# A change to a kernel

A Trainium2 kernel in raw Bass. Each change is traced through the code before it is run; then its result is given, and at the end why.

## The inputs

From the reference program:

~~~python
D_MODEL = 1024
BATCH = 1
SEQ = 256
DEPTH = 1
GRID_W = 64
CTX_LEN = 256
CHUNK = 128
RET_HEADS = 4
RET_DK = 128
RET_DV = 128
ML_HEADS = 4
ML_DH = 128
RET_W = RET_HEADS * RET_DK
RET_VW = RET_HEADS * RET_DV
ML_W = ML_HEADS * ML_DH
N_ML_GATES = 4 * ML_HEADS
FFN_HIDDEN = -((-8 * D_MODEL) // (3 * 256)) * 256
ROPE_BASE = 10000.0
EPS = 1e-6
IN_WIDTHS = (RET_W, RET_W, RET_VW, RET_VW, ML_W, ML_W, ML_W, ML_W, N_ML_GATES, D_MODEL, D_MODEL)
IN_COLS = sum(IN_WIDTHS)
DEPTH_2 = 2
NORM_EPS = 1e-6
NEG_INF = -1e30
A_HEADS = 8
A_KV_HEADS = 2
A_HEAD_DIM = 64
WINDOW = 128
A_BLOCK = 128
B_WIDTH = 512
B_GROUPS = 4
B_CHUNK = 128
C_HEADS = 8
C_Q_LORA = 384
C_KV_LORA = 256
C_NOPE = 64
C_ROPE = 32
C_V = 64
C_BLOCK = 128
D_WIDTH = 512
D_CONV = 3
N_EXPERTS = 16
EXPERT_FF = 1024
EC_FACTOR = 2
A_Q_W = A_HEADS * A_HEAD_DIM
A_KV_W = A_KV_HEADS * A_HEAD_DIM
EVEN_CTX_COLS = 2 * A_KV_W
EVEN_IN = EVEN_CTX_COLS + A_Q_W + 2 * B_WIDTH
EVEN_OUT = A_Q_W + B_WIDTH
def setup_inputs(seed=0):
    out = dict(first_inputs(seed))
    for name, value in second_inputs(seed + 1).items():
        if name != "x":
            out[name + "_2"] = value
    return out
def setup_inputs(seed=0):
    import zlib
    import numpy as np
    out = dict(_drawn_inputs(seed))
    spreads = {}
    factors = {'norm1_gain': 4.389,
     'norm2_gain': 7.098,
     'mod_b_2': 3.621,
     'norm2_g_2': 3.657,
     'ev_sink_2': 8.0,
     'ev_sgu_norm_g_2': 5.561,
     'ev_sgu_b_2': 2.891,
     'od_q_norm_g_2': 8.0,
     'od_w_uq_2': 2.916,
     'od_kv_norm_g_2': 8.0}
    for name, (base, spread) in spreads.items():
        noise = np.random.default_rng([zlib.crc32(name.encode()), seed]).standard_normal(out[name].shape)
        drawn = base * np.exp(spread * noise) if base else spread * noise
        out[name] = jnp.asarray(drawn.astype(out[name].dtype))
    for name, factor in factors.items():
        out[name] = (out[name] * factor).astype(out[name].dtype)
    return out
~~~

## The kernel

This version passes the check below. Parts that the changes do not touch are left out, as marked.

~~~python
from contextlib import ExitStack
import concourse.bass as bass
import numpy as np
from concourse import mybir
F32 = mybir.dt.float32
ACT = mybir.ActivationFunctionType
ALU = mybir.AluOpType
AX = mybir.AxisListType.X
P = 128
D = 1024
KD = D // P
N = 256
# ... lines 13 to 17 left out
EARLY, SLOTS = 6, 7
E = 16
CAP = 32
SPREAD = 12
FF = 1024
# ... lines 23 to 26 left out
C_ID, C_LE, C_GE, C_ONE, C_SWAP, C_SEL, C_IOTA, C_PICK, C_RT, C_END = 0, 128, 256, 384, 512, 640, 644, 676, 680, 714
R_TS, R_ST, R_T1, R_TR, R_COS, R_SIN, R_SF, R_SB, R_END = 0, 256, 512, 768, 1024, 1280, 1536, 1538, 1540
# ... lines 29 to 35 left out
def rope_table(per_head, heads):
    half = per_head // 2
# ... lines 38 to 43 left out
    assert cos.shape[0] == half
    return (np.tile(np.concatenate([cos, cos]), (heads, 1)),
            np.tile(np.concatenate([-sin, sin]), (heads, 1)))
def swap_matrix(size, per_head, start=0):
    m = np.zeros((P, P), np.float32)
    half = per_head // 2
    for i in range(start, size):
        o = (i - start) % per_head
        m[i + half if o < half else i - half, i] = 1.0
    return m
def shape_constants():
# ... lines 55 to 58 left out
    c[:, C_LE:C_LE + P] = le
    c[:, C_GE:C_GE + P] = le.T
    c[:, C_ONE:C_ONE + P] = 1.0
# ... lines 62 to 76 left out
    r[:, R_COS:R_COS + N], r[:, R_SIN:R_SIN + N] = rope_table(P, 1)
# ... lines 78 to 93 left out
def k_major(w, c0, width):
    k = w.shape[0] // P
# ... lines 96 to 100 left out
def weight_blocks(w):
# ... lines 102 to 143 left out
    turns = [(0, j) for j in range(4)]
    for e in range(1, E):
        turns += [(e, j) for j in range(4)] + [(e - 1, 4), (e - 1, 5)]
    turns += [(E - 1, 4), (E - 1, 5)]
    out += [(f"x0_{6 * e + j}", None, None) for e, j in turns]
# ... lines 149 to 158 left out
    out += [(f"x1_{6 * e + j}", None, None) for e, j in turns]
    return out
def expert_blocks(w):
    parts = []
    for a in (w["exp_w1_2"], w["exp_w3_2"], w["exp_w2_2"]):
        parts.append(a.reshape(DEPTH2, E, 2, 4, P, FF).transpose(0, 1, 2, 4, 3, 5).reshape(DEPTH2, E, 2, P, 4 * FF))
    return np.stack(parts, axis=2).reshape(DEPTH2, E, 6, P, 4 * FF)
def vector_columns(w):
    out = np.zeros((P, V_END), np.float32)
    for at, name in ((V_BADA, "b_ada"), (V_BM, "mod_b_2"), (V_N1, "norm1_gain"), (V_N2, "norm2_gain"),
# ... lines 169 to 172 left out
        out[:, at:at + rows.shape[0]] = rows.T
# ... lines 174 to 190 left out
def laid_out(w):
    out = {"vectors": vector_columns(w), "gates": gate_columns(w), "experts": expert_blocks(w)}
# ... lines 193 to 200 left out
    widths = [(name, width, 0 if a is None else a.shape[1]) for name, width, a in named_blocks]
    return {name: np.ascontiguousarray(a) for name, a in out.items()}, widths
class Jobs:
    def __init__(self, banks, filled, drained):
        self.banks, self.filled, self.drained = banks, filled, drained
        self.place, self.turns = {}, [0] * 8
        self.next_bank, self.next_late = 0, 4
    def new(self, job, late=False):
        assert job not in self.place, job
# ... lines 210 to 213 left out
        self.turns[b] += 1
        self.place[job] = (b, self.turns[b])
        return self.turns[b]
    def at(self, job):
        return self.place[job]
    def bank(self, job):
        return self.banks[:, self.at(job)[0], :]
    def is_free(self, job):
        b, turn = self.at(job)
        return self.drained[b], turn - 1
    def fills(self, job):
        return self.filled[self.at(job)[0]], 1
    def is_filled(self, job):
        b, turn = self.at(job)
        return self.filled[b], turn
    def is_drained(self, job):
        b, turn = self.at(job)
# ... lines 231 to 233 left out
        self.jobs, self.own, self.flag = jobs, own, flag
# ... lines 235 to 246 left out
def two_blocks(nc, t, widths, out):
    with ExitStack() as ctx:
        def sb(name, cols):
            return ctx.enter_context(nc.sbuf_tensor(name, [P, cols], F32))
        semaphores = {}
        def flag(name):
            if name not in semaphores:
                semaphores[name] = ctx.enter_context(nc.semaphore(name))
            return semaphores[name]
        ring = ctx.enter_context(nc.sbuf_tensor("ring", [P, SLOTS, 4096], F32))
# ... lines 257 to 260 left out
        const = sb("const", C_END)
        phase = sb("phase", R_END)
# ... lines 263 to 271 left out
        router_w = ctx.enter_context(nc.sbuf_tensor("router_w", [P, KD, 32], F32))
        banks = ctx.enter_context(nc.psum_tensor("banks", [P, 8, 512], F32))
        def carve(at, *shape):
            n = int(np.prod(shape))
            assert at + n <= 16384, (at, shape)
            v = arena[:, at:at + n]
            if len(shape) == 1:
                return v
            names = "abcd"[:len(shape)]
            return v.rearrange(f"p ({' '.join(names)}) -> p {' '.join(names)}",
                               **dict(zip(names[1:], shape[1:])))
        ident = const[:, C_ID:C_ID + P]
        tri_le, tri_ge = const[:, C_LE:C_LE + P], const[:, C_GE:C_GE + P]
        ones = const[:, C_ONE:C_ONE + P]
        swap128 = const[:, C_SWAP:C_SWAP + P]
        iota = const[:, C_IOTA:C_IOTA + CAP]
# ... lines 288 to 366 left out
        def late_work(l, e):
# ... lines 368 to 371 left out
            at = {(g, n): 4 * g + 5 + n if g < 2 else (13, 13, 14, 14)[n]
                  for g in range(3) for n in range(4)}
            sums = [("cb", s, g, n) for g, n in at if at[g, n] == e for s in streams]
# ... lines 375 to 379 left out
        def spread_at(l, place, e):
            rounds = (0, 1)[:2 - l]
            return {"widened_0": [(e - 2, 0)] if e >= E - 2 else [],
                    "widened_1": [(e - 2, n0) for n0 in rounds[1:]] if e == E - 1 else [],
                    "halved": [(e - 1, n0) for n0 in rounds[1:]] if e in (E - 3, E - 1) else [],
                    "turned": [(E - 2, 0)] if e == E - 1 else []}[place]
        logit = carve(14336, 64)
        affp = carve(14464, TC, 48)
        aw = carve(14560, N)
        mk = carve(14816, N)
        no = carve(15072, N)
        router_part = [carve(15360, N), carve(15616, N)]
        counted = carve(15872, N)
        shifted_w = sil_c[:].rearrange("p k n -> p (k n)").rearrange("p (s k e) -> p s k e", s=2, e=E)
        bias_part, router_bias = (gcols[:].rearrange("p a n -> p (a n)")[:, 32 * i:32 * i + 32] for i in range(2))
        rws = [phase[:, 1024 + P * l:1024 + P * l + P].rearrange("p (k e) -> p k e", e=E) for l in range(DEPTH2)]
        blocks, at = [], 0
        for name, width, cols in widths:
            src = t["weights"][at:at + P * cols].rearrange("(p n) -> p n", p=P) if cols else None
            blocks.append((name, cols, src))
            at += P * cols
# ... lines 401 to 414 stand in the diff
                s = n % (EARLY if index[name] < index["ekv"] else SLOTS)
                n += 1
                before[name], holder[s] = holder[s], name
            place[name] = s
            turns[s] += name not in LAST_BLOCKS
            landed[name] = 16 * turns[s]
        last_job = {}
        MOD_STREAMS = {f"{l}{b}": ns for l, members, ns in (
            ("a", range(4, 12), 1), ("c", range(4, 12), 1), ("c", range(4), 2), ("b", range(12), 2)) for b in members}
        mod_order = list(MOD_STREAMS)
# ... lines 425 to 431 stand in the diff
            expert_steps += [(e, 1), (e, 2), (e - 1, 5), (e, 3), (e, 4), (e - 1, 6), (e - 1, 7)]
        expert_steps[-1:] = [(E - 1, 5), (E - 2, 7), (E - 1, 6), (E - 1, 7)]
        def expert_at(l, e, step):
            return XJ * E * l + expert_steps.index((e, step)) + 1
        def turned_home(l, e):
            return carve(3072 * (2 - l), 512) if e == E - 1 else x_gT
        def arrives(name):
            return arrived[place[name]], landed[name]
        def slot(name, width):
            return ring[:, place[name], 0:4096 // width * width].rearrange("p (k n) -> p k n", n=width)
        def scattered(name):
            if name[1] == "0":
                return [carve(12288, 2048), flat(sel_of[1]), flat(sel_of[3])]
            return [carve(10240, 2048), carve(13312, 1024), phase[:, 0:1024]]
        def expert_rows(name):
            s = place[name]
# ... lines 448 to 459 stand in the diff
        def columns(a, n):
            return a.unsqueeze(2).broadcast_to((a.shape[0], a.shape[1], n))
        def over(a, n):
            return a.unsqueeze(1).broadcast_to((a.shape[0], n, a.shape[1]))
        block = ctx.enter_context(nc.Block())
        EVEN_TILES = [(s, j, c) for s in range(2) for j in range(4) for c in range(TC)]
        ODD_TILES = [(0, j, c) for j in range(4) for c in range(TC)]
        PV_BEHIND = 3
        CONV_AT = {0: ("ohh", 0), 2: ("ohh", 1)}
        MODL = {"a": 0, "b": 1, "c": 2}
        @block.tensor
        def _(eng):
            mm = nc.tensor.matmul
            def used(name, job):
# ... lines 474 to 480 stand in the diff
                for at, src in pieces:
                    k = src.shape[0]
                    m = src.shape[1]
                    ins = nc.tensor.transpose(o[0:m, at:at + k], src, ident[0:k, 0:k])
                return ins
            def mod_rows(l, b):
                eng.wait_ge(*arrives(f"{l}{b}"))
                w = slot(f"{l}{b}", 512)
                job = f"mod_{l}{b}"
                if jobs.new(job) > 1:
                    eng.wait_ge(*jobs.is_free(job))
                o = jobs.bank(job)
                for r in range(2):
                    for g in range(4):
                        k = 4 * r + g
                        ins = mm(o[32 * g:32 * g + 32, :], sil_c[:, k, :], w[:, k, :],
                                 start=(r == 0), stop=(r == 1), skip_group_check=True)
                ins.then_inc(*jobs.fills(job))
                used(f"{l}{b}", job)
            def mod_cols(l, b):
# ... lines 501 to 505 left out
                for c in range(4):
                    ins = mm(o[:, 2 * c:2 * c + 2], modrow[:, P * c:P * c + P], const[:, C_SEL:C_SEL + 2],
# ... lines 508 to 518 left out
            def sil_row(v):
                for half in range(2):
                    job = f"sil{v}{half}"
# ... lines 522 to 524 left out
                    for k in range(4):
                        ins = mm(o[:, P * k:P * k + P], sil_c[:, 4 * half + k, v:v + 1].broadcast_to((P, P)), ident,
                                 start=True, stop=True)
                    ins.then_inc(*jobs.fills(job))
            def sum_squares(tag, s):
# ... lines 530 to 532 left out
                for k in range(KD):
# ... lines 534 to 536 left out
                    ins = mm(o[:, 0:N], ones, hT[:, s, k, :], start=(k == 0), stop=(k == KD - 1))
# ... lines 538 to 541 left out
            def project(pieces, first=()):
                for j, (dst, terms) in enumerate(pieces):
                    for i, (a, b) in enumerate(terms):
# ... lines 545 to 547 left out
                        ins = mm(dst, a, b, start=(i == 0), stop=(i == len(terms) - 1))
# ... lines 549 to 561 left out
            def first_gates():
                eng.wait_ge(flag("gate_weights_in"), 16)
                for s in (1, 0):
# ... lines 565 to 569 left out
                    for r in range(2):
                        for g in range(4):
                            k = 2 * g + r
                            ins = mm(o[32 * g:32 * g + 32, 0:N], mg_w[:, k, :], hT[:, s, k, :],
                                     start=(r == 0), stop=(r == 1), skip_group_check=True)
                    ins.then_inc(*jobs.fills(f"gate_parts{s}"))
                for s in (1, 0):
# ... lines 577 to 579 left out
                    mm(jobs.bank(f"gates{s}")[:, 0:N], mg_spread, mg_part[s],
                       start=True, stop=True).then_inc(*jobs.fills(f"gates{s}"))
            for n in ("rk", "rv", "mk", "mv"):
# ... lines 583 to 593 left out
                if n == "rv":
# ... lines 595 to 606 left out
                    mm(o[:, 0:64], mc[0:64, :].broadcast_to((64, P)), ident[0:64, 0:64], start=True, stop=True).then_inc(*jobs.fills("mc_rep"))
# ... lines 608 to 688 left out
            def ml_scores(h):
                for d in range(2):
# ... lines 691 to 695 left out
                    mm(o[:, 0:N], ident[0:64, r:r + 1].broadcast_to((64, P)), row_c[0:64, :],
# ... lines 697 to 804 left out
            def even_q(j, s):
                o = jobs.bank(f"e_q{j}")
                w = slot("eq", 512)
                for k in range(KD):
                    for half in range(2):
                        ins = mm(o[64 * half:64 * half + 64, N * s:N * s + N],
                                 w[:, k, 64 * (j + 4 * half):64 * (j + 4 * half) + 64],
                                 hT[:, s, k, :], start=(k == 0), stop=(k == KD - 1), skip_group_check=True)
# ... lines 813 to 836 left out
            def attention(tag, tiles, p, pT, scores, values):
                T = len(tiles)
                for i in range(T + PV_BEHIND):
                    if i < T:
# ... lines 841 to 845 left out
                        for y in range(2):
                            job = f"{tag}_s{i}{y}"
                            a, b = scores(s, c, j, y)
                            mm(jobs.bank(job)[:, 0:b.shape[-1]], a, b, start=True, stop=True).then_inc(*jobs.fills(job))
# ... lines 850 to 859 left out
                    if i >= PV_BEHIND:
# ... lines 861 to 869 left out
                        for q in range(kc):
                            for y in range(2):
                                mm(o[64 * y:64 * y + 64, P * c:P * c + P], values(s, q, j, y), pT[n % 2][:, y, q, :],
                                   start=(q == 0), stop=(q == kc - 1), skip_group_check=True)
                        eng.wait_ge(flag(f"reciprocal_{tag}"), n + 1)
                        for y in range(2):
                            ins = mm(o[64 * y:64 * y + 64, N + P * c:N + P * c + P],
                                     att[:, n % 4, y:y + 1].broadcast_to((P, 64)), ident,
                                     start=True, stop=True, skip_group_check=True)
# ... lines 879 to 922 left out
            def routing_bias(l, streams):
# ... lines 924 to 928 left out
                mm(jobs.bank(job)[:, 0:m], ones, bias_part[:, 0:m], start=True, stop=True).then_inc(*jobs.fills(job))
# ... lines 930 to 934 left out
            def routing_round(l, streams, a):
                for s in streams:
# ... lines 937 to 942 left out
                    for j in range(2):
                        mm(o[32 * j:32 * j + 32, 0:N], router_w[:, 2 * a + j, :], (xT, cT)[s][:, 2 * a + j, :],
                           start=(a == 0), stop=(a == 3), skip_group_check=True)
                    for j in range(2):
                        ins = mm(o[64 + 32 * j:96 + 32 * j, 0:N], ones[:, 0:32], hT[:, s, 2 * a + j, :],
                                 start=(a == 0), stop=(a == 3), skip_group_check=True)
# ... lines 949 to 963 left out
            for b in range(2):
                eng.wait_ge(*arrives(f"eo{b}"))
                w = slot(f"eo{b}", 512)
                for a in range(4):
# ... lines 968 to 972 left out
                    for i, k in enumerate(order):
# ... lines 974 to 979 left out
                        ins = mm(o[:, :], w[:, k, P * a:P * a + P], e_cat[:, k, :], start=(i == 0), stop=(i == 7))
# ... lines 981 to 988 left out
            def routed(l, streams):
                job = f"rt{l}"
                o = jobs.bank(job)
                for s in streams:
                    eng.wait_ge(*jobs.is_drained(f"rl{l}{s}"))
                    for c in range(TC):
                        n = 17 * (2 * s + c)
                        ins = mm(o[:, n:n + 17], router_part[s][:, P * c:P * c + P],
                                 const[:, C_RT + 17 * s:C_RT + 17 * s + 17], start=True, stop=True)
                ins.then_inc(*jobs.fills(job))
                half = (3, 1)[l]
                token_tiles = [(s, c, a) for s in streams for c in range(TC) for a in range(2)]
                for s, c, a in token_tiles[:half]:
# ... lines 1002 to 1007 left out
                if jobs.new(f"at{l}") > 1:
                    eng.wait_ge(*jobs.is_free(f"at{l}"))
                turn(f"at{l}", [(P * c, affp[:, c, :]) for c in range(TC)]).then_inc(*jobs.fills(f"at{l}"))
                for s, c, a in token_tiles[half:]:
# ... lines 1012 to 1057 left out
            def combine_spread(l, G, e, rounds):
# ... lines 1059 to 1062 left out
                for n0 in rounds:
# ... lines 1064 to 1068 left out
                    for j in range(2):
                        for s, n in members:
                            q, at = divmod(P * (2 * n + j), FF // G)
                            r = CAP * (len(streams) * q + s)
                            ins = mm(jobs.bank(f"cl{l}{s}{e}{n}")[:, N * j:N * j + N],
                                     spread_y(l, e)[r:r + CAP, at:at + P], spread_gates(e)[r:r + CAP, :],
                                     start=True, stop=True, skip_group_check=True)
                            if j == 1:
                                ins.then_inc(*jobs.fills(f"cl{l}{s}{e}{n}"))
            def experts(l, G):
                M = P // G
                W = FF // G
                streams = ((0, 1), (0,))[l]
                for b in range(4):
                    eng.wait_ge(drained[b], jobs.turns[b])
                for s in streams:
                    eng.wait_ge(*jobs.is_drained(f"gq{l}{s}00"))
                def blocks_of(e, which):
                    for half in range(2):
                        j = 2 * which + half
                        name = f"x{l}_{6 * e + j}"
                        if name not in LAST_BLOCKS:
                            eng.wait_ge(*arrives(name))
                        yield half, expert_rows(name)
                def widened(e, which):
                    xc = x_slots(l)[:, e]
                    if e > 0 and which == 0:
                        eng.wait_ge(flag("expert_silu"), E * l + e)
                    for half, w in blocks_of(e, which):
                        if e + which == 0 and half == 1:
                            for s in streams:
# ... lines 1100 to 1108 stand in the diff
                                eng.wait_ge(flag("y_by_act"), E * l + e - 1)
                                eng.wait_ge(flag("y_by_dve"), E * l + e - 1)
                            filler(banks[:, 2 + which, N:2 * N], 5)
                def gated_turned(e):
                    eng.wait_ge(flag("expert_gated"), E * l + e + 1)
                    for j in range(W // P):
                        ins = nc.tensor.transpose(banks[:, 2, P * j:P * j + P], x_g[:, P * j:P * j + P], ident)
                    ins.then_inc(flag("experts_pe"), 1)
                def late(e):
                    for kind, s, *rest in late_work(l, e):
                        if kind == "GT":
                            gate_rows_turned(l, s, *rest)
                        elif kind == "gq":
                            gather_four(l, s, *rest)
                        else:
                            combine(l, s, *rest, late=True)
                def narrowed(e):
                    eng.wait_ge(flag("expert_gatedT"), E * l + e + 1)
                    if e > 0:
                        eng.wait_ge(flag("y_by_act"), E * l + e)
                        eng.wait_ge(flag("y_by_dve"), E * l + e)
                    gT = turned_home(l, e)[:, 0:W].rearrange("p (j q m) -> p j q m", q=G, m=M)
                    for last, n0 in spread_at(l, "turned", e):
                        combine_spread(l, G, last, (n0,))
                    for half, w in blocks_of(e, 2):
                        if e == E - 2 and half == 1:
                            gated_turned(E - 1)
                        if half == 1:
                            for last, n0 in spread_at(l, "halved", e):
                                combine_spread(l, G, last, (n0,))
                        for k in range(4):
                            kk = 4 * half + k
                            if e == E - 1 and half == 1:
                                eng.wait_ge(flag(f"last_rows_{l}{k}"), 16)
                            for q in range(G):
                                ins = mm(banks[M * q:M * q + M, 3, 0:W], gT[:, kk % (W // P), kk // (W // P), :],
                                         w[k][:, W * q:W * q + W], start=(kk == 0), stop=(kk == 7),
                                         skip_group_check=True)
                        ins.then_inc(flag("experts_pe"), 1)
                        if l == 1 and e >= E - 3 and (e < E - 1 or half == 0):
                            filler(banks[:, 0 if (e, half) == (E - 2, 1) else 2, N:2 * N], 5 if e < E - 1 else 3)
# ... lines 1150 to 1170 left out
            experts(0, 2)
# ... lines 1172 to 1178 left out
            for s in (1, 0):
# ... lines 1180 to 1186 left out
                for r in range(2):
                    for g in range(4):
                        ins = mm(o[32 * g:32 * g + 32, N * s:N * s + N], w[:, 4 * r + g, 256:288], hT[:, s, 4 * r + g, :],
                                 start=(r == 0), stop=(r == 1), skip_group_check=True)
# ... lines 1191 to 1204 left out
            project([(o[:, :], [(ones, o_sq[:, j, :]) for j in range(2)])]).then_inc(*jobs.fills("ss_kv"))
            eng.wait_ge(flag("odd_consts_in"), 16)
            eng.wait_ge(*jobs.is_drained("okr_parts"))
            for n, at, width in (("okr", M_SUM, 512), ("osk", M_SUM + 32, N)):
                if jobs.new(n) > 1:
                    eng.wait_ge(*jobs.is_free(n))
                mm(jobs.bank(n)[64:96, 0:width], phase[:, at:at + 32], o_kr_parts[:, 0:width],
# ... lines 1212 to 1221 left out
            project([(o[:, 0:N], [(ones, sq3[:, j, :]) for j in range(3)])]).then_inc(*jobs.fills("ss_q"))
# ... lines 1223 to 1226 left out
            for a in range(4):
# ... lines 1228 to 1231 left out
                for j in range(2):
                    for z in range(2):
                        h = 2 * a + z
                        ins = mm(o[64 * z:64 * z + 64, :], w[:, j, P * h:P * h + 64], o_ckv[:, j, :],
                                 start=(j == 0), stop=(j == 1), skip_group_check=True)
# ... lines 1237 to 1257 left out
            for a in range(4):
# ... lines 1259 to 1262 left out
                mm(o[0:96, :], phase[0:96, M_SWAP:M_SWAP + 96], o_q[0:96, 2 * a:2 * a + 2, :],
# ... lines 1264 to 1298 left out
            experts(1, 4)
            sum_squares("out", 0)
        @block.sync
        def _(eng):
            def load(name):
                _, cols, src = blocks[index[name]]
                if name[0] == "x":
                    l, i = name[1:].split("_")
                    cols, src = 4096, t["experts"][int(l), int(i) // 6, int(i) % 6]
                s = place[name]
                if name in LAST_BLOCKS:
                    for k, rows in enumerate(expert_rows(name)):
                        eng.dma_start(rows, src[:, FF * k:FF * k + FF]).then_inc(flag(f"last_rows_{l}{k}"), 16)
                elif s == SLOTS + 2:
                    at = 0
                    for home in scattered(name):
                        n = home.shape[1]
                        eng.dma_start(home, src[:, at:at + n]).then_inc(arrived[s], 16)
                        at += n
                elif s == SLOTS + 1:
                    eng.dma_start(flat(cT[:]), src[:, 0:2048]).then_inc(arrived[s], 16)
                    eng.dma_start(flat(hT[:, 1]), src[:, 2048:4096]).then_inc(arrived[s], 16)
                elif s == SLOTS:
                    eng.dma_start(carve(4096, 4096), src).then_inc(arrived[s], 16)
                else:
                    eng.dma_start(ring[:, s, 0:cols], src).then_inc(arrived[s], 16)
            def load_rows(name, ks):
# ... lines 1326 to 1332 stand in the diff
                    if place[name] == EARLY:
                        eng.wait_ge(flag("mods_summed"), len(mod_order))
                elif gone in mod_order:
                    eng.wait_ge(flag("mods_summed"), mod_order.index(gone) + 1)
                elif gone[0] == "x":
                    l, i = gone[1:].split("_")
                    done = (1, 2, 3, 4, 6, 7)[int(i) % 6]
                    eng.wait_ge(flag("experts_pe"), expert_at(int(l), int(i) // 6, done))
                else:
                    eng.wait_ge(*jobs.is_filled(last_job[gone]))
            eng.dma_start(const[:], t["const_all"]).then_inc(flag("consts_in"), 16)
            eng.dma_start(vec[:], t["vectors"]).then_inc(flag("vectors_in"), 16)
            eng.dma_start(flat(cT[:]), t["ctx"]).then_inc(flag("ctx_in"), 16)
            eng.dma_start(flat(xT[:]), t["x"]).then_inc(flag("x_in"), 16)
            names = [name for name, _, _ in blocks]
            for name in names[:5]:
                load(name)
            eng.dma_start(phase[:], t["const_ret"]).then_inc(flag("ret_consts_in"), 16)
            eng.dma_start(carve(G0 + 2944, 384), t["gates"]).then_inc(flag("gate_weights_in"), 16)
            for name in names[5:]:
                if name in beside:
                    continue
                if before[name] == "m_up":
                    eng.wait_ge(*jobs.is_filled(last_job["m_up"]))
                    eng.dma_start(flat(cT[:]), t["ctx_2"]).then_inc(flag("ctx2_in"), 16)
                    eng.dma_start(phase[:, 0:M_END], t["const_even"]).then_inc(flag("even_consts_in"), 16)
                    eng.dma_start(e_gain, t["sgu_gain"].broadcast_to((P, 512))).then_inc(flag("gain_in"), 16)
                    eng.dma_start(flat(e_ws), t["sgu_w"]).then_inc(flag("ws_in"), 16)
                    eng.dma_start(phase[:, 1024:1024 + P * DEPTH2], t["router"]).then_inc(flag("router_in"), 16)
                if name == "x0_0":
                    eng.wait_ge(*jobs.is_filled("eu3"))
                    eng.dma_start(flat(e_bias), t["sgu_bias"].broadcast_to((P, 512))).then_inc(flag("bias_in"), 16)
                if name == "ock":
                    eng.wait_ge(flag("att_out_even"), 1)
                    eng.dma_start(phase[:, 0:M_END], t["const_odd"]).then_inc(flag("odd_consts_in"), 16)
                if before[name] == "eo0":
# ... lines 1369 to 1374 stand in the diff
                    load_rows("x1_2", (0, 1, 2))
                    eng.wait_ge(flag("conv"), 1)
                    load("x1_9")
                release(name)
                if before[name] == "oo1":
                    load("x1_8")
                load(name)
                if before[name] == "oo1":
                    eng.wait_ge(*jobs.is_filled("rl10"))
                    load_rows("x1_2", (3,))
                if before[name] == "eo1":
# ... lines 1386 to 1391 stand in the diff
                              flat(xT[:, 4 * a:4 * a + 4, :])).then_inc(flag("out_written"), 16)
            eng.wait_ge(flag("out_written"), 32)
        def shift_of(L, which, c, k):
            return mod[:, L, KD * which + k, c:c + 1]
        x_junk = carve(15648, P)
        @block.scalar
        def _(eng):
            act = Lane(jobs, flag("act_done"), flag)
            A = nc.scalar.activation
            def mod_copy(l, b):
                eng.wait_ge(*jobs.is_filled(f"mod_{l}{b}"))
                o = jobs.bank(f"mod_{l}{b}")
                A(modrow, o[:, :], ACT.Copy).then_inc(*act.frees(f"mod_{l}{b}"))
            def squares(s, src, residuals=None, chunks=None):
                eng.wait_ge(*act.last)
                for a in range(4):
                    for job in (residuals[a] if residuals else ()):
                        eng.wait_ge(*jobs.is_drained(job))
                    if chunks:
                        eng.wait_ge(flag(chunks), 2 * a + 2)
                    A(hT[:, s, 2 * a:2 * a + 2], src[:, 2 * a:2 * a + 2], ACT.Square).then_inc(*act.raises("squares"))
# ... lines 1413 to 1417 left out
            def affine(s, L, c, which, hname):
                for k in range(0, KD, 2):
                    A(hT[:, s, k, :], hT[:, s, k, :], ACT.Identity, scale=gainA[:, s, k:k + 1],
                      bias=shift_of(L, which, c, k)).then_inc(*act.raises(hname))
            def scale_shift(tag, s, L, c, which, hname):
                for a in range(4):
                    eng.wait_ge(flag(f"{tag}_divided{s}"), a + 1)
                    A(hT[:, s, 2 * a, :], hT[:, s, 2 * a, :], ACT.Identity, scale=gainA[:, s, 2 * a:2 * a + 1],
                      bias=shift_of(L, which, c, 2 * a)).then_inc(*act.raises(hname))
# ... lines 1427 to 1444 left out
            def log_sigmoid_part(dst, x, flagged):
# ... lines 1446 to 1450 left out
                A(dst, dst, ACT.Ln, bias=ones[0:dst.shape[0], 0:1]).then_inc(*act.raises(flagged))
# ... lines 1452 to 1468 left out
            for n, dst in (("rk", rkT), ("rv", rv), ("mk", mkT), ("mv", mv)):
# ... lines 1470 to 1478 left out
                for c in range(TC):
# ... lines 1480 to 1484 left out
                    if n[1] == "k":
                        A(flat(dst[:, 2 * c:2 * c + 2, :]), o[:, :], ACT.Copy, scale=HD_SCALE).then_inc(*act.frees(job))
# ... lines 1487 to 1492 left out
            for h in range(HEADS):
                A(decay[:, h, 0:N], phase[:, R_TS:R_TS + N], ACT.Exp, scale=lg[:, h:h + 1]).then_inc(*act.steps())
                ins = A(decay[:, h, N:2 * N], phase[:, R_ST:R_ST + N], ACT.Exp, scale=lg[:, 4 + h:5 + h])
# ... lines 1496 to 1498 left out
            for n, dst in (("rq", rqT), ("mq", mqT)):
                for c in range(TC):
# ... lines 1501 to 1505 left out
                    A(flat(dst[:, 2 * c:2 * c + 2, :]), o[:, :], ACT.Copy).then_inc(*act.frees(f"x_{n}{c}"))
# ... lines 1507 to 1514 left out
            def ret_decays(h):
# ... lines 1516 to 1519 left out
                for d in range(2):
                    eng.wait_ge(*act.last)
                    A(q_ret[:, h % 2, d, :], phase[:, (R_T1, R_TR)[d]:(R_T1, R_TR)[d] + N], ACT.Exp,
                               scale=lg[:, 4 * d + h:4 * d + h + 1]).then_inc(*act.raises("ret_decay"))
            def gate_copy(h):
                job = f"bg{h // 2}{h % 2}"
                eng.wait_ge(*jobs.is_filled(job))
                A(flat(sig_r[:, 2 * h:2 * h + 2, :]), jobs.bank(job)[:, :], ACT.Copy).then_inc(*act.frees(job))
# ... lines 1528 to 1567 left out
            A(flat(sig_r), flat(sig_r), ACT.Sigmoid).then_inc(*act.raises("sig_r"))
            for b in (2, 3):
                for a in range(2):
# ... lines 1571 to 1573 left out
                    A(flat(sig_m[:, n:n + 2, :]), o[:, :], ACT.Sigmoid).then_inc(*act.frees(f"bg{b}{a}"))
            for m in range(2):
                for a in range(2):
                    eng.wait_ge(*jobs.is_filled(f"yT{m}{a}"))
                    o = jobs.bank(f"yT{m}{a}")
                    A(flat(yT[:, 4 * m + 2 * a:4 * m + 2 * a + 2, :]), o[:, :], ACT.Copy).then_inc(*act.frees(f"yT{m}{a}"))
# ... lines 1580 to 1596 left out
            def attention(tag, tiles, p, pT, scale, with_sink):
                T = len(tiles)
                for i in range(T + 2):
# ... lines 1600 to 1624 left out
                    if tag == "oa" and i in CONV_AT:
# ... lines 1626 to 1628 left out
                        A(flat(o_hh[:, 2 * a:2 * a + 2, :]), o[:, :], ACT.Copy).then_inc(*act.frees(f"{n}{a}"))
# ... lines 1630 to 1697 left out
            def experts(l, G):
                W = FF // G
                streams = ((0, 1), (0,))[l]
                def turned_by_act(e):
                    eng.wait_ge(flag("experts_pe"), expert_at(l, e, 5))
                    A(turned_home(l, e)[:, 0:W], banks[:, 2, 0:W], ACT.Copy).then_inc(flag("expert_gatedT"), 1)
                def y_by_act(e):
# ... lines 1705 to 1709 left out
                    if e >= SPREAD:
                        A(spread_y(l, e)[0:64, 0:W], banks[0:64, 3, 0:W], ACT.Copy).then_inc(flag("y_by_act"), 1)
                        return
                    for q in range(G // 2):
                        ins = A(y_of(l, 0, g)[CAP * i:CAP * i + CAP, W * q:W * q + W],
                                banks[P // G * q:P // G * q + CAP, 3, 0:W], ACT.Copy)
                    if G == 2:
                        ins = A(y_of(l, 1, g)[CAP * i:CAP * i + CAP, 0:W], banks[32:64, 3, 0:W], ACT.Copy)
                    ins.then_inc(flag("y_by_act"), 1)
                for e in range(E):
# ... lines 1720 to 1722 left out
                    A(x_sil[:, 0:W], banks[:, 0, 0:W], ACT.Silu).then_inc(flag("expert_silu"), 1)
# ... lines 1724 to 1728 left out
                    if e == SPREAD:
                        for s in streams:
                            eng.wait_ge(*jobs.is_drained(f"GT{l}{s}2"))
                        for last in range(SPREAD, E):
                            at = CAP * (last - SPREAD)
                            for r in range(4):
                                ins = A(spread_gates(last)[CAP * r:CAP * r + CAP, :],
                                        GT[r % len(streams)][at:at + CAP, 3, :], ACT.Copy)
# ... lines 1737 to 1744 left out
            experts(0, 2)
# ... lines 1746 to 1763 left out
            def conv_gate(a):
                eng.wait_ge(*jobs.is_filled(f"ogb{a}"))
                o = jobs.bank(f"ogb{a}")
                A(flat(o_gb[:, 2 * a:2 * a + 2, :]), o[:, :], ACT.Copy).then_inc(*act.frees(f"ogb{a}"))
# ... lines 1768 to 1778 left out
            A(flat(o_sq)[:, 0:768], flat(o_cq), ACT.Square).then_inc(*act.raises("sq_q"))
# ... lines 1780 to 1794 left out
            for a in range(4):
                eng.wait_ge(*jobs.is_filled(f"oq{a}"))
                o = jobs.bank(f"oq{a}")
                A(flat(o_q[0:96, 2 * a:2 * a + 2, :]), o[0:96, :], ACT.Copy).then_inc(*act.frees(f"oq{a}"))
            for a in range(2):
                eng.wait_ge(*jobs.is_filled(f"ogc{a}"))
                o = jobs.bank(f"ogc{a}")
                A(flat(o_gc[:, 2 * a:2 * a + 2, :]), o[:, :], ACT.Copy).then_inc(*act.frees(f"ogc{a}"))
# ... lines 1803 to 1806 left out
            experts(1, 4)
# ... lines 1808 to 1810 left out
        def _(eng):
# ... lines 1812 to 1822 left out
            def sil_rows_copied(v):
                for half in range(2):
                    job = f"sil{v}{half}"
                    eng.wait_ge(*jobs.is_filled(job))
                    V.tensor_copy(sil_rows[v][:, 512 * half:512 * half + 512], jobs.bank(job)[:, :]).then_inc(*dve.frees(job))
# ... lines 1828 to 1848 left out
            def gains(s, L, c, which, gain):
                eng.wait_ge(*dve.last)
                STT(gainA[:, s, :], mod[:, L, KD * which:KD * which + KD, c], 1.0, vec[:, gain:gain + KD], ALU.add, ALU.mult).then_inc(*dve.steps())
# ... lines 1852 to 1859 left out
            def normalise(tag, s, src, dst):
                o = reciprocal_rms(f"{tag}_ss{s}")
                TT(dst, src[:], over(o, KD), ALU.mult).then_inc(*dve.frees(f"{tag}_ss{s}"))
# ... lines 1863 to 1869 left out
            def affine(s, L, c, which, hname):
                eng.wait_ge(*dve.last)
                for k in range(1, KD, 2):
                    TS(hT[:, s, k, :], hT[:, s, k, :], gainA[:, s, k:k + 1], shift_of(L, which, c, k),
                       ALU.mult, ALU.add).then_inc(*dve.raises(hname))
            def scale_shift(tag, s, src, L, which, hname):
                o = reciprocal_rms(f"{tag}_ss{s}")
                divided = flag(f"{tag}_divided{s}")
                def shifted(a):
                    k = 2 * a + 1
                    eng.wait_ge(divided, a + 1)
                    TS(hT[:, s, k, :], hT[:, s, k, :], gainA[:, s, k:k + 1], shift_of(L, which, s, k),
                       ALU.mult, ALU.add).then_inc(*dve.raises(hname))
                for a in range(4):
                    TT(hT[:, s, 2 * a:2 * a + 2, :], src[:, 2 * a:2 * a + 2, :], over(o, 2),
# ... lines 1885 to 1890 left out
            def residual(job, x, n0, L, which, c):
                eng.wait_ge(*jobs.is_filled(job))
                o = jobs.bank(job)
                for j in range(2):
                    ins = STT(x[:, n0 + j, :], o[:, N * j:N * j + N], mod[:, L, KD * which + n0 + j, c:c + 1],
# ... lines 1896 to 1924 left out
            for d in range(2):
                eng.wait_ge(*dve.last)
                ins = TT(src_ret[:, d, :, :], over(lg[:, 4 * d:4 * d + 4], 2),
                         columns(phase[:, R_SF + 2 * d:R_SF + 2 * d + 2], 4), ALU.mult)
# ... lines 1929 to 1938 left out
            def gate_rows(s, which):
                eng.wait_ge(*jobs.is_filled(f"gates{s}"))
                o = jobs.bank(f"gates{s}")
                for y, r in enumerate((rI, rF)):
                    src = o[64 * y:64 * y + 64, 0:N]
                    bias = gate_bias[64 * y:64 * y + 64, :]
                    eng.wait_ge(*dve.last)
                    TS(r[0:32, :], fwd(src), bias[0:32, :], None, ALU.add).then_inc(*dve.steps())
                    eng.wait_ge(*dve.last)
                    ins = TS(r[32:64, :], bwd(src), bias[32:64, :], None, ALU.add)
# ... lines 1949 to 1953 left out
                eng.wait_ge(flag("log1p"), 2 + which)
# ... lines 1955 to 1958 left out
            def unflip(dst, src):
                eng.wait_ge(*dve.last)
                V.tensor_copy(dst[0:32, :], fwd(src)).then_inc(*dve.steps())
                eng.wait_ge(*dve.last)
                V.tensor_copy(dst[32:64, :], bwd(src)).then_inc(*dve.steps())
# ... lines 1964 to 2021 left out
            for d in range(2):
                eng.wait_ge(*jobs.is_filled(f"s_ret{d}"))
                o = jobs.bank(f"s_ret{d}")
                V.tensor_copy(flat(s_ret[:, d, :, :]), o[:, :]).then_inc(*dve.frees(f"s_ret{d}"))
            for d in range(2):
                for a in range(2):
                    eng.wait_ge(*jobs.is_filled(f"s_ml{d}{a}"))
                    o = jobs.bank(f"s_ml{d}{a}")
                    V.tensor_copy(flat(s_ml[:, d, 2 * a:2 * a + 2, :]), o[:, 0:258]).then_inc(*dve.frees(f"s_ml{d}{a}"))
            mod_sum("c", 8)
            for i, (n, x) in enumerate((("rk", rkT), ("rq", rqT))):
                for a in range(2):
# ... lines 2034 to 2037 left out
                    TT(o2, o2, over(phase[:, R_SIN:R_SIN + N], 2), ALU.mult).then_inc(*dve.steps())
                    eng.wait_ge(flag("rope_cos"), 2 * i + a + 1)
                    eng.wait_ge(*dve.last)
                    TT(flat(x[:, 2 * a:2 * a + 2, :]), flat(x[:, 2 * a:2 * a + 2, :]), o, ALU.add).then_inc(*dve.steps())
# ... lines 2042 to 2186 left out
            def attention(tag, tiles, scale, mask, with_sink, dst):
                T = len(tiles)
                for i in range(T + PV_BEHIND + 1):
# ... lines 2190 to 2200 left out
                    if i < T:
# ... lines 2202 to 2208 left out
                        for y in range(2):
                            eng.wait_ge(*jobs.is_filled(f"{tag}_s{i}{y}"))
                            o = jobs.bank(f"{tag}_s{i}{y}")
                            if mask and s == 0:
                                at, m = mask[c]
                                eng.wait_ge(*dve.last)
                                TT(o[:, at:at + P], o[:, at:at + P], m, ALU.add).then_inc(*dve.steps())
# ... lines 2216 to 2238 left out
            V.tensor_copy(flat(e_v), o[:, :]).then_inc(*dve.frees("e_v"))
            eng.wait_ge(flag("even_consts_in"), 16)
            cosA, sinA = phase[:, M_COS:M_COS + N], phase[:, M_SIN:M_SIN + N]
# ... lines 2242 to 2269 left out
            attention("ea", EVEN_TILES, 64.0 ** -0.5,
                      [(P, phase[:, M_HI:M_HI + P]), (0, phase[:, M_LO:M_LO + P])], True, e_cat)
            raise_after("att_out_even")
            def router_scaled(l, streams):
# ... lines 2274 to 2277 left out
                for s in streams:
                    eng.wait_ge(*dve.last)
                    TT(router_w[:, :, E * s:E * s + E], rws[l], columns(gainA[:, s, :], E), ALU.mult).then_inc(*dve.steps())
# ... lines 2281 to 2300 left out
            def routed(l, streams):
# ... lines 2302 to 2333 left out
                eng.wait_ge(*jobs.is_filled(f"at{l}"))
                found = jobs.bank(f"at{l}")[0:48, 0:N]
                for r in range(CAP // 8):
# ... lines 2337 to 2340 left out
                    ins.then_inc(*(dve.frees(f"at{l}") if r == 0 else dve.steps()))
# ... lines 2342 to 2350 left out
                def selected(s, half, c):
                    S = sel_of[2 * s][:, c, 256 * half:256 * half + 256].rearrange("p (e m) -> p e m", m=CAP)
                    at = 48 * c + 32 * s + 8 * half
                    return TT(S, over(iota, 8), columns(turned[:, at:at + 8], CAP), ALU.is_equal)
# ... lines 2355 to 2394 left out
            def experts(l, G):
                W = FF // G
                streams = ((0, 1), (0,))[l]
                def y_by_dve(e):
                    g, i = e // 4, e % 4
                    eng.wait_ge(flag("experts_pe"), expert_at(l, e, 7))
                    if e >= SPREAD:
                        V.tensor_copy(spread_y(l, e)[64:P, 0:W], banks[64:P, 3, 0:W]).then_inc(flag("y_by_dve"), 1)
                        return
                    for q in range(G // 2, G):
                        ins = V.tensor_copy(y_of(l, 0, g)[CAP * i:CAP * i + CAP, W * q:W * q + W],
                                            banks[P // G * q:P // G * q + CAP, 3, 0:W])
                    if G == 2:
                        ins = V.tensor_copy(y_of(l, 1, g)[CAP * i:CAP * i + CAP, W:2 * W], banks[96:128, 3, 0:W])
                    ins.then_inc(flag("y_by_dve"), 1)
                for e in range(E):
# ... lines 2411 to 2420 left out
                    TT(x_g[:, 0:W], x_sil[:, 0:W], banks[:, 1, 0:W], ALU.mult).then_inc(flag("expert_gated"), 1)
                    for last, n0 in spread_at(l, "widened_1", e):
                        spread_combined(l, G, last, (n0,))
                    for kind, s, *rest in late_work(l, e):
                        if kind == "GT":
# ... lines 2426 to 2428 left out
                            V.tensor_copy(flat(GT[s][:, rest[0]:rest[0] + 2, :]), o[:, :]).then_inc(*dve.frees(job))
# ... lines 2430 to 2438 left out
                for place in ("turned", "halved"):
                    for last, n0 in spread_at(l, place, E - 1):
# ... lines 2441 to 2447 left out
            experts(0, 2)
# ... lines 2449 to 2497 left out
            experts(1, 4)
            normalise_gain("out", V_FG2, "out_normed")
        @block.gpsimd
        def _(eng):
# ... lines 2502 to 2514 left out
            for i, (n, x) in enumerate((("rk", rkT), ("rq", rqT))):
# ... lines 2516 to 2526 left out
                for a in range(2):
# ... lines 2528 to 2530 left out
                    G.tensor_tensor(x[:, 2 * a:2 * a + 2, :], x[:, 2 * a:2 * a + 2, :],
                                              over(phase[:, R_COS:R_COS + N], 2), ALU.mult).then_inc(*pool.raises("rope_cos"))
# ... lines 2533 to 2550 left out
            cosA = phase[:, M_COS:M_COS + N]
# ... lines 2552 to 2593 left out
def kernel(**inputs):
# ... lines 2595 to 2600 left out
    for name, a in named.items():
        arrays[f"in_{name}_dram"] = a
        t[name] = nc.dram_tensor(f"in_{name}_dram", a.shape, mybir.dt.from_np(a.dtype), kind="ExternalInput").ap()
# ... lines 2604 to 2608 left out
~~~

## The check

Each version is built for the chip and then run in the instruction-level simulator with its race detector on. The run must end, and the outputs must be finite and agree with the reference within bounds. A version can fail by a data race, a semaphore race, a deadlock, NaN or inf, wrong values, a read of memory that it has not written, or a refusal by the build. The simulator fills memory that was never written with NaN and refuses most reads of bytes that still belong to an earlier tile.

## Change 1, to the kernel above

~~~diff
--- before.py
+++ after.py
@@ -401,14 +401,14 @@
         index = {name: i for i, (name, _, _) in enumerate(blocks)}
         place, before, landed = {}, {}, {}
         beside = {"x0_2": SLOTS + 2, "x0_8": SLOTS, "x1_7": SLOTS, "x1_8": SLOTS + 1, "x1_9": SLOTS + 2,
-                  "x1_2": SLOTS + 3}
+                  "x1_2": SLOTS + 3, "x0_3": SLOTS + 4}
         LAST_BLOCKS = [f"x{l}_{6 * E - 1}" for l in range(DEPTH2)]
-        holder, turns = [None] * SLOTS, [0] * (SLOTS + 4)
+        holder, turns = [None] * SLOTS, [0] * (SLOTS + 5)
         n = 0
         for name, _, _ in blocks:
             if name in beside:
                 s = beside[name]
-                turns[s] += s - SLOTS
+                turns[s] += (0, 1, 2, 3, 5)[s - SLOTS]
             else:
                 if name == "ekv":
                     n = EARLY
@@ -425,7 +425,7 @@
         filled = [flag(f"psum_filled_{b}") for b in range(8)]
         drained = [flag(f"psum_drained_{b}") for b in range(8)]
         jobs = Jobs(banks, filled, drained)
-        arrived = [flag(f"weights_in_slot_{s}") for s in range(SLOTS + 4)]
+        arrived = [flag(f"weights_in_slot_{s}") for s in range(SLOTS + 5)]
         XJ = 7
         expert_steps = [(0, j) for j in (1, 2, 3, 4)]
         for e in range(1, E):
@@ -448,12 +448,19 @@
             if s == SLOTS + 1:
                 parts = [cT[:, 0:4, :], cT[:, 4:8, :], hT[:, 1, 0:4, :], hT[:, 1, 4:8, :]]
                 return [flat(a) for a in parts]
+            if s == SLOTS + 4:
+                quarters = (const[:, C_LE:C_LE + N], carve(16128, N), phase[:, R_SIN:R_SIN + N], flat(router_w[:]))
+                return [carve(2048, FF), carve(2048 + FF, FF), phase[:, 0:FF], quarters]
             if s == SLOTS + 3:
                 return [carve(1024 * k + 1024, 1024) for k in range(3)] + [flat(sel_of[1])]
             if s == SLOTS + 2:
                 return [a[:, FF * i:FF * i + FF] for a in scattered(name) for i in range(a.shape[1] // FF)]
             base = carve(4096, 4096) if s == SLOTS else ring[:, s, :]
             return [base[:, FF * k:FF * k + FF] for k in range(4)]
+        def row_parts(row, a, n):
+            if isinstance(row, tuple):
+                return [(N * i, row[a // N + i]) for i in range(n // N)]
+            return [(0, row[:, a:a + n])]
         def flat(a):
             names = "abcd"[:len(a.shape) - 1]
             return a.rearrange(f"p {' '.join(names)} -> p ({' '.join(names)})") if len(names) > 1 else a
@@ -474,7 +481,7 @@
                 last_job[name] = job
             def filler(o, n):
                 for _ in range(n):
-                    ins = mm(o, ones, const[:, 0:N], start=True, stop=True)
+                    ins = mm(o, ones, const[:, C_ONE:C_ONE + N], start=True, stop=True)
                 return ins
             def turn(job, pieces):
                 o = jobs.bank(job)
@@ -1100,9 +1107,10 @@
                                 eng.wait_ge(*jobs.is_drained(f"gq{l}{s}01"))
                         for k in range(4):
                             for q in range(G):
-                                ins = mm(banks[M * q:M * q + M, which, 0:W], xc[:, 4 * half + k, :],
-                                         w[k][:, W * q:W * q + W], start=(half == 0 and k == 0),
-                                         stop=(half == 1 and k == 3), skip_group_check=True)
+                                for at, part in row_parts(w[k], W * q, W):
+                                    ins = mm(banks[M * q:M * q + M, which, at:at + part.shape[1]],
+                                             xc[:, 4 * half + k, :], part, start=(half == 0 and k == 0),
+                                             stop=(half == 1 and k == 3), skip_group_check=True)
                         ins.then_inc(flag("experts_pe"), 1)
                         if l == 1 and e >= E - 3:
                             if which == 1:
@@ -1326,7 +1334,9 @@
                 l, i = name[1:].split("_")
                 src = t["experts"][int(l), int(i) // 6, int(i) % 6]
                 for k in ks:
-                    eng.dma_start(expert_rows(name)[k], src[:, FF * k:FF * k + FF]).then_inc(arrived[place[name]], 16)
+                    for at, part in row_parts(expert_rows(name)[k], 0, FF):
+                        n = part.shape[1]
+                        eng.dma_start(part, src[:, FF * k + at:FF * k + at + n]).then_inc(arrived[place[name]], 16)
             def release(name):
                 gone = before[name]
                 if gone is None:
@@ -1369,6 +1379,10 @@
                     eng.wait_ge(*jobs.is_filled("ea_o7"))
                     eng.wait_ge(*jobs.is_drained("em3"))
                     load("x0_8")
+                    src = t["experts"][0, 0, 3]
+                    eng.dma_start(carve(2048, 2 * FF), src[:, 0:2 * FF]).then_inc(arrived[place["x0_3"]], 16)
+                    eng.wait_ge(flag("att_out_even"), 1)
+                    load_rows("x0_3", (2,))
                 if before[name] == "oo0":
                     eng.wait_ge(*jobs.is_filled("oa_o3"))
                     load("x1_7")
@@ -1386,6 +1400,7 @@
                     for s in range(2):
                         eng.wait_ge(*jobs.is_filled(f"rl0{s}"))
                     load("x0_2")
+                    load_rows("x0_3", (3,))
             for a in range(2):
                 eng.wait_ge(flag("out_normed"), 4 * a + 4)
                 eng.dma_start(out[:, 1024 * a:1024 * a + 1024],
~~~

### Trace

1. The diff, hunk by hunk.
 - Placement: `"x0_3": SLOTS + 4` is place 11. `turns` grows to 12 entries and the amount added becomes `(0, 1, 2, 3, 5)[s - SLOTS]`.
 - `arrived` grows to 12 semaphores.
 - `expert_rows` gains a case: two arena rows at 2048 and 3072, `phase[:, 0:1024]`, and a tuple of four 256-column quarters. `row_parts` is new.
 - `filler` reads `const[:, C_ONE:C_ONE + N]` in place of `const[:, 0:N]`.
 - `widened` splits its matmul over parts.
 - `load_rows` splits its DMA over parts.
 - The sync queue gains loads at `before[name] == "eo0"`, with a wait on `att_out_even`, and at `"eo1"`.

2. Semaphore count of place 11. `turns[11]` becomes 5, then `turns[s] += name not in LAST_BLOCKS` makes it 6, so `landed` is 96. The DMAs are one for `carve(2048, 2 * FF)` (16), one for row 2 (16), and four for the quarters of row 3 (64). The sum is 96, so the wait passes only when every byte has landed; the Trainium skill says that only the full count means all data landed. Older places keep their values: 7 adds 0, 8 adds 1, 9 adds 2, 10 adds 3. Place 9 serves two blocks, which reach 48 and 96 as before.

3. Ring shift. `x0_3` no longer takes a ring slot, so later blocks move one place. The order in `turns` starts x0_0, x0_1, x0_2, x0_3, x0_6 to x0_9, x0_4, x0_5. Of these, x0_2, x0_3 and x0_8 are now beside. If x0_0 directly follows eo1, the ring order after eo0 is eo1, x0_0, x0_1, x0_6, x0_7, x0_9, x0_4. Then x0_4 replaces eo0 and x0_5 replaces eo1; formerly these were x0_9 and x0_4. `before`, `landed` and `release` all derive from the same tables, so each wait follows the shift. Blocks more than seven ring places later keep the same predecessors.

4. Can the sync queue lock up on the new `att_out_even` wait? The queue already waits there for `ea_o7` filled and `em3` drained. `att_out_even` is raised by the vector queue after `attention("ea", ...)`, which ends with the drain of the last output. eo0 and eo1 stand earlier in the block order and are already issued. `router_in` and `bias_in` are issued at earlier blocks. The attention does not need x0_4 or later. The wait at eo1 for `rl00` and `rl01` was there already. PE needs the quarters only in `widened(0, 1)`, half 1, and they are issued before the next ring load, which waits on expert progress. No cycle appears.

5. Shapes of the split matmul. Only j = 3 of expert 0 holds a tuple, so it is reached with l = 0, G = 2, W = 512, e = 0, which = 1, half = 1, k = 3.
 - q = 0: `row_parts(w[3], 0, 512)` gives (0, row[0]) and (256, row[1]).
 - q = 1: a = 512 gives (0, row[2]) and (256, row[3]).
 The outputs are columns 0:256 and 256:512 of bank 1, at partitions 64q to 64q + 63. A plain row gives `(0, row[:, W*q:W*q+W])`, the old operand.
 Does splitting break accumulation? The start is set only at half 0, k = 0, on x0_2, whose rows are plain and cover all 512 columns. The split matmuls carry start False and so add. The stop flag does nothing on the chip, by the Trainium skill on PSUM. `ins` ends as the last matmul, so `experts_pe` still rises once per half. `narrowed`, which indexes `w[k][:, ...]`, sees only j = 4 and 5, never a tuple.

6. Sources of the loads. Rows 0 and 1 come as one DMA from `src[:, 0:2048]` into arena 2048:4096, matching the two carves. Row 2 takes `src[:, 2048:3072]`. Row 3 takes `FF * 3 + at` with at = 0, 256, 512, 768. `x1_2` still goes through one part per row. `flat(router_w[:])` is 8 × 32 = 256 columns. `carve(16128, N)` ends at exactly 16384, which its assert allows.

7. Row 2 in `phase[:, 0:1024]`. Even constants live in 0:M_END and serve the even masks and rope. `att_out_even` follows the whole even attention, and the older `const_odd` load trusts the same guard. Is `phase[:, 1024:1280]`, the router weights, touched? No: row 2 stops at 1024 and the third quarter begins at R_SIN = 1280. Does `const_odd` overwrite row 2 too early? The sync queue reaches "ock" after the layer-0 expert blocks, whose `release` waits demand `experts_pe` values far past expert 0. It is ordered.

8. Row 3, quarter by quarter, issued after `rl00` and `rl01` are filled.
 - `const` 128:384 covers `tri_le` and `tri_ge`. The printed reader that would still come later was `filler`, through 0:256. It now reads 384:640, which is ones and the swap matrix, written by `consts_in` and outside the quarter. Ident at 0:128, the ones, iota and C_RT stay whole. No printed later line names `tri_le` or `tri_ge`.
 - Arena 16128:16384 starts where `counted`, at 15872:16128, ends, so routing scratch does not meet it.
 - `phase` 1280:1536 was the first block's sine table, long used.
 - `router_w` has its last layer-0 read in the matmuls that fill `rl0`, so the waits cover it.

9. Does layer 1 read expert weights left in `router_w`? `router_scaled(1, ...)` writes only columns 0:16 for stream 0, and the matmul reads all 32. Columns 16:32 formerly held layer-0 weights and now hold finite expert weights. They make logit rows for the absent stream, just as the stale values did. For stream 0, `const[:, C_RT:C_RT + 17]` is unchanged and must already have rejected those rows. Finite values stay harmless. The layer-1 write comes after the vector queue has waited on expert progress, hence after the read.

10. Arena 2048:4096 before the load. The load follows `ea_o7` filled and `em3` drained, the same two waits that free 4096:8192. The `ea_o7` fill comes after the last value matmul and after the reciprocal wait. The carves of the even stage are in omitted lines, so whether a live tile such as `e_cat` lies there is not decided by the print. The layer-1 `turned_home` at 3072:3584 and `x1_2` come far later. For layer 0 `turned_home` of the last expert is at 6144, outside.

11. Weighing: counts, shapes, accumulation and the queue order all agree. The riskiest new access is the overwrite of the triangles in `const`, closed by the changed `filler` line together with the `rl0` waits. Next is arena 2048:4096, guarded by `ea_o7` and `em3` but with its prior tenants unprinted. No printed line leads to a failure; the forecast is a pass, with some doubt for the hidden carves.

Verdict before the run: it passes the check (chance of passing: 77 in 100).

### Result

The version passed the check. It also gave the right result on a Trainium2 chip.

## Why change 1 passed

A near version failed with a data race:

~~~text
RaceCondition: Single-core race (core 0)
READ(const) without proper synchronization with prior op WRITE(const) that updates weights_in_slot_11 to 48, but this READ only waited on weights_in_slot_11 >= 0. The prior op is SDMA packets on HWDGE queue of SP (qSPDynamicHW) engines 0,1,2,3,4,5,6,7,8,9,10,11,12,13,14,15 (#102 on engine 0).
Prior Instruction I-6936 :  SP DMACopy out=[dt.float32@const_set+128:[[714, 128], [1, 256]]] in=[dt.float32@in_experts_dram_set+1575936:[[4096, 128], [1, 256]]] queue=qSPDynamicHW mode=Copy oob_is_err=True cce_op=AluOpType.bypass single_packet=False ant_dge_precooked=True  update:S[weights_in_slot_11]+=16
[cut]
~~~

From that version to this one:

~~~diff
--- before.py
+++ after.py
@@ -482,5 +482,5 @@
             def filler(o, n):
                 for _ in range(n):
-                    ins = mm(o, ones, const[:, 0:N], start=True, stop=True)
+                    ins = mm(o, ones, const[:, C_ONE:C_ONE + N], start=True, stop=True)
                 return ins
             def turn(job, pieces):
~~~

The tightest place is the fourth row of `x0_3`. Its first quarter is `const[:, C_LE:C_LE + N]`, columns 128 to 383, overwritten by a DMA while the tensor queue still issues `filler` matmuls. The old operand `const[:, 0:N]` covers columns 0 to 255, so it overlaps the quarter in 128 to 255. `filler` waits on nothing for that DMA. The new operand, `const[:, C_ONE:C_ONE + N]`, covers 384 to 639, outside the quarter.

The near version differs only in that operand. Its message names a write at `const_set+128`, 256 columns wide, from the experts tensor, raising `weights_in_slot_11` to 48, and a READ of `const` that waited for `weights_in_slot_11 >= 0`. Place 11 is `x0_3`; 48 is 32 for rows 0 and 1 and row 2, plus 16 for the first quarter. The cut message does not show the reader, but only the `filler` operand differs and with it the race is gone, so the reader is a `filler` matmul. In the kernel before the change no weights were loaded into `const`, so the old operand was safe.

The deciding rule comes from code and message: an access by a compute engine to bytes that a DMA of the sync queue writes must be ordered with that DMA by a semaphore.

The trace in hindsight. The forecast was right. Step 8 decided it: the moved `filler` read leaves the overwritten columns, as the near run confirms.

Step 3 holds where it says "Then x0_4 replaces eo0 and x0_5 replaces eo1". On its own order, eo1, x0_0, x0_1, x0_6, x0_7 and x0_9 stand between eo0 and x0_4, so x0_4 is seven ring places after eo0 and replaces it, and x0_5 follows into eo1's place. 

Steps 8 and 10 rested on left-out lines: later readers of the triangles, and the tenants of arena 2048:4096. The pass, in the simulator's race detector and in the agreement of the outputs with the reference within bounds, settles both for the simulator; the chip run gave the right result.

To carry over. When a weight load is sent into part of a constant table, compare its column range with every operand that later reads the table, including dummy matmuls whose results are not used.
